# A change to a kernel

A Trainium2 kernel in raw Bass. Each change is traced through the code before it is run; then its result is given, and at the end why.

## The inputs

From the reference program:

~~~python
D_MODEL = 1024
BATCH = 1
SEQ = 256
DEPTH = 2
EPS = 1e-6
ROPE_THETA = 10000.0
N_BRANCH = 3
LRU_WIDTH = 512
LRU_BLOCKS = 8
LRU_BLOCK = LRU_WIDTH // LRU_BLOCKS
LRU_CONV = 4
LRU_C = 8.0
RET_HEADS = 8
RET_DK = 64
RET_DV = 64
RET_CHUNK = 128
MLA_HEADS = 8
MLA_Q_RANK = 384
MLA_KV_RANK = 256
MLA_NOPE = 64
MLA_ROPE = 32
MLA_V = 64
ATTN_BLOCK = 128
D_FF = 2816
FFN_CONV = 3
IN_SIZES = (LRU_WIDTH, LRU_WIDTH,
            RET_HEADS * RET_DK, RET_HEADS * RET_DK, RET_HEADS * RET_DV, RET_HEADS * RET_DV,
            MLA_Q_RANK, MLA_KV_RANK, MLA_ROPE,
            N_BRANCH * D_MODEL)
N_IN = (2 * LRU_WIDTH + 2 * RET_HEADS * RET_DK + 2 * RET_HEADS * RET_DV
        + MLA_Q_RANK + MLA_KV_RANK + MLA_ROPE + N_BRANCH * D_MODEL)
kernel_name = "hybrid_lru_retention_mla_convglu"
~~~

The reference program's inputs, by name, type and shape:

~~~text
x: float32 [1, 256, 1024]
c: float32 [1, 1024]
positions: int32 [1, 256]
ada_w: float32 [2, 1024, 6144]
ada_b: float32 [2, 6144]
mix_pre_g: float32 [2, 1024]
mix_post_g: float32 [2, 1024]
w_in: float32 [2, 1024, 6816]
lru_conv_w: float32 [2, 4, 512]
lru_conv_b: float32 [2, 512]
lru_wa: float32 [2, 8, 64, 64]
lru_ba: float32 [2, 512]
lru_wx: float32 [2, 8, 64, 64]
lru_bx: float32 [2, 512]
lru_lambda: float32 [2, 512]
lru_wo: float32 [2, 512, 1024]
ret_wo: float32 [2, 512, 1024]
mla_q_norm_g: float32 [2, 384]
mla_w_uq: float32 [2, 384, 768]
mla_kv_norm_g: float32 [2, 256]
mla_w_ukv: float32 [2, 256, 1024]
mla_wo: float32 [2, 512, 1024]
w_out: float32 [2, 1024, 1024]
ffn_pre_g: float32 [2, 1024]
ffn_post_g: float32 [2, 1024]
ffn_w_up: float32 [2, 1024, 5632]
ffn_conv_w: float32 [2, 3, 5632]
ffn_conv_b: float32 [2, 5632]
ffn_w_down: float32 [2, 2816, 1024]
~~~

## The kernel

This version passes the check below. Parts that the changes do not touch are left out, as marked.

~~~python
from contextlib import ExitStack
import numpy as np
import concourse.bass as bass
from concourse import mybir
P = 128
F32 = mybir.dt.float32
F32R = mybir.dt.float32r
I32 = mybir.dt.int32
ACT = mybir.ActivationFunctionType
ALU = mybir.AluOpType
AX_X = mybir.AxisListType.X
EPS = 1e-6
ROPE_THETA = 10000.0
LRU_C = 8.0
RING = 3
HEADS = 8
# ... lines 17 to 21 left out
    def at(self, l, k):
        return l * self.n + k
# ... lines 24 to 31 left out
        half = dim // 2
# ... lines 33 to 61 left out
NPAR = 2 * P + 48
def vectors(inputs):
    L = inputs["ada_b"].shape[0]
    packed = np.zeros((P, L, NPAR), np.float32)
# ... lines 66 to 75 left out
def trunk_kernel(nc, A, consts, out):
    L, N_ADA, D = A["ada_rows"].shape
    T = A["x"].shape[1]
    DK = D // P
    TC = T // P
    FF = A["ffn_w_down"].shape[1]
    NFF = FF // P
    W = A["lru_wo"].shape[1]
    WK = W // P
    QR = A["mla_w_uq"].shape[1]
    KVR = A["mla_w_ukv"].shape[1]
    QK, KVK = QR // P, KVR // P
    DQK = A["mla_w_uq"].shape[2] // HEADS
# ... lines 89 to 94 left out
    BW = 256
# ... lines 96 to 100 left out
    J = {}
    def block(name, src, k, cols):
        J[name] = len(mixer_blocks)
# ... lines 104 to 129 left out
    NM = len(mixer_blocks)
    PAIRS = NFF // 2
    NB = NM + 3 * PAIRS
    assert (NM, NB) == (40, 73)
    SLOT, order = [], list(range(RING))
# ... lines 135 to 146 stand in the diff
            return ctx.enter_context(nc.sbuf_tensor(name, shape, dt))
        def sem(name):
            return ctx.enter_context(nc.semaphore(name))
        def sig(name, per_layer):
            return Sig(sem(name), per_layer)
        PS = ctx.enter_context(nc.psum_tensor("banks", [P, 8, 512], F32))
        raw = sb("raw", [P, RING, 2048])
        w_hi = sb("w_hi", [P, RING, 2048], F32R)
        w_lo = sb("w_lo", [P, RING, 2048], F32R)
# ... lines 156 to 172 left out
        sums, part = sb("sums", [P, 2, TC, 2]), sb("part", [P, 2, TC])
# ... lines 174 to 182 left out
        tmp = sb("tmp", [P, 5, T])
# ... lines 184 to 190 left out
        oa_hi, oa_lo = sb("oa_hi", [P, 4, T], F32R), sb("oa_lo", [P, 4, T], F32R)
        ob_hi, ob_lo = sb("ob_hi", [P, 5, T], F32R), sb("ob_lo", [P, 5, T], F32R)
# ... lines 193 to 201 left out
        decay = cst[:, c0:c0 + HEADS * T].rearrange("p (h t) -> p h t", h=HEADS)
        mask = piece(c0 + HEADS * T, 3 * P)
# ... lines 204 to 210 stand in the diff
        NT = 3 * DK
        ADA0 = 2 * DK
        c_in, cst_in, pos_in, x_in, vec_in = (sem(n) for n in ("c_in", "cst_in", "pos_in", "x_in", "vec_in"))
        tables_in = sem("tables_in")
        ada_in = [sem(f"ada_in{i}") for i in range(ADA0 // 2 + 1)]
        cbc_ps, cbc_ev = sem("cbc_ps"), sem("cbc_ev")
        ada0_used, ada0_red, wbd_zero = sem("ada0_used"), sem("ada0_red"), sem("wbd_zero")
        mod0_evac, mod0_ready = sem("mod0_evac"), sem("mod0_ready")
        sig_c, c_ready, pro = sem("sig_c"), sem("c_ready"), sem("pro_dve")
        st_zero = sem("st_zero")
        ang_ready, trig_ready = sem("ang_ready"), sem("trig_ready")
        sp_a, sp_d = sem("sp_act"), sem("sp_dve")
        adw_in = [sem(f"adw_in{i}") for i in range(2)]
        ada_red = sig("ada_red", 2 * NT)
        tick, sp_tick = sem("pool_tick"), sem("sp_tick")
# ... lines 226 to 262 left out
        up_c0, up_c1, up_c = sig("up_c0", 2 * PAIRS), sig("up_c1", 2 * PAIRS), sig("up_c", 2 * PAIRS)
        f_gl, f_t, f_hi, f_lo = (sig(n, PAIRS) for n in ("f_gl", "f_t", "f_hi", "f_lo"))
        out_done = sem("out_done")
        def ada0_buf(t):
            def half(b, i):
                return b[:, 4 * i:4 * i + 4, :].rearrange("p a b -> p (a b)")
            return (raw[:, 1, 0:D], raw[:, 1, D:2 * D], raw[:, 2, 0:D], raw[:, 2, D:2 * D], half(EF, 0), half(EF, 1), half(AB, 0),
                    half(AB, 1), half(CD, 0), half(CD, 1), grow[:], half(h32, 1), adw[:, 0, :], adw[:, 1, :],
                    half(lat, 0), half(tmp, 0))[t]
        ON_PE = (0, 2, 8, 10)
        def ada0_landed(n):
            return (ada_in[n // 2], 32) if n < 14 else (ada_in[n - 7], 16)
# ... lines 275 to 298 stand in the diff
                v = v.rearrange("p (k n) -> p k n", k=QK)
                nope = v[:, :, 0:2 * P].rearrange("p k (h n) -> p k h n", h=4)
                odd, even = (v[:, :, 2 * P + 64 * i:2 * P + 64 * i + 64].rearrange("p k (h n) -> p k h n", h=2) for i in range(2))
            else:
                v = v.rearrange("p (k h n) -> p k h n", k=QK, h=4)
                nope, odd, even = v[:, :, :, 0:64], v[:, :, 1:4:2, 64:DQK], v[:, :, 0:4:2, 64:DQK]
            return [nope, odd, even]
# ... lines 306 to 308 left out
        def ffn_shape(t, slot, kind):
            k = 2 if kind == "down" else DK
            return t[:, slot, :].rearrange("p (k n) -> p k n", k=k)
        blk = ctx.enter_context(nc.Block())
        @blk.sync
        def _(sp):
            sp.dma_start(ccol[:, 0, :], A["c_cols"]).then_inc(c_in, 16)
            sp.dma_start(cst[:, 0:NFIRST], consts[:, 0:NFIRST]).then_inc(cst_in, 16)
            sp.dma_start(x[:], A["x"].rearrange("o (c p) d -> p (o c) d", p=P)).then_inc(x_in, 16)
            for n in range(ADA0):
                row = D * (n % 2) + P * (n // 2)
                src = A["ada_first"][ON_PE.index(n)] if n in ON_PE else A["ada_rows"][0, row:row + P, :]
                sp.dma_start(ada0_buf(n), src).then_inc(ada0_landed(n)[0], 16)
                if n == 3:
# ... lines 323 to 339 stand in the diff
                        sp.wait_ge(wbd_zero, 1)
                        for m, name in enumerate(("lru_wa", "lru_wx")):
                            for b in range(2):
                                blockw = A[name][bass.ds(l, 1)].rearrange("a (i b) h k -> (a b) h i k", b=2)[b]
# ... lines 344 to 362 stand in the diff
                sp.wait_ge(x_ready.s, x_ready.at(L, n + 1))
                sp.dma_start(out_v[:, c, cols], x[:, c, cols]).then_inc(out_done, 16)
            sp.wait_ge(out_done, 32 * TC)
        @blk.gpsimd
        def _(pool):
            pool.sem_inc(lo_ready.s, RING)
            pool.sem_inc(blk_used.s, RING)
# ... lines 370 to 373 left out
            def load(n, slot):
                pool.dma_start(adw[:, slot, :], ada_v[:, bass.ds(n + ADA0, 1), :].rearrange("p a d -> p (a d)")).then_inc(adw_in[slot], 16)
# ... lines 376 to 378 left out
            with pool.Fori(0, TILES // 2 - 1) as it:
                for slot in range(2):
                    pool.wait_ge(ada_red.s, it * 2 + (1 + slot))
# ... lines 382 to 384 left out
        def _(act):
# ... lines 386 to 390 left out
            for i in range(2):
                act.wait_ge(cbc_ps, i + 1)
                A_(cbc[:, 512 * i:512 * i + 512], PS[:, i, :], ACT.Copy).then_inc(cbc_ev, 1)
            act.wait_ge(x_in, 16)
            act.sem_inc(x_ready.s, 2 * TC)
            def sines(first):
                act.wait_ge(ang_ready, 1 + first // 2)
# ... lines 398 to 400 left out
                act.wait_ge(sp_d, 2)
                A_(spt[:, 2], spt[:, 1], ACT.Exp, scale=-1.0).then_inc(sp_a, 1)
# ... lines 403 to 437 stand in the diff
                junk = ((pbuf, ptb) if first else (lat, tmp))[c][:].rearrange("p a b -> p (a b)")[:, 0:512] if first else                     (lat, tmp)[c][:].rearrange("p a b -> p (a b)")[:, cols]
                act.wait_ge(x_ready.s, x_ready.at(l, 2 * n + half + 1))
                A_(junk, x[:, c, cols], ACT.Square, accum_out=sums[:, 0, c, half:half + 1]).then_inc(n_ss.s, 1)
                act.wait_ge(n_ss.s, n_ss.at(l, 2 * n + half + 1))
                if half == 0:
                    A_(part[:, 0, c:c + 1], sums[:, 0, c, 0:1], ACT.Identity, scale=1.0 / D, bias=eps).then_inc(n_pt.s, 1)
                else:
                    act.wait_ge(n_pt.s, n_pt.at(l, n + 1))
                    A_(st[:, 2 + c:3 + c], sums[:, 0, c, 1:2], ACT.Sqrt, scale=1.0 / D, bias=part[:, 0, c:c + 1]).then_inc(n_sq.s, 1)
            def modulate(l, n, c, half):
                cs = slice(P * c, P * c + P)
# ... lines 449 to 454 left out
            def h_high(l, n, c, half):
                cs, ks = slice(P * c, P * c + P), slice(4 * half, 4 * half + 4)
                act.wait_ge(n_ha.s, n_ha.at(l, h_step(l, n, c, half)))
                act.wait_ge(n_hd.s, n_hd.at(l, h_step(l, n, c, half)))
                A_(h_hi[:, ks, cs], h32[:, ks, cs], ACT.Copy).then_inc(n_hi.s, 1)
            def post_square(l, ph, c, half):
# ... lines 461 to 468 left out
                if half == 0:
                    A_(part[:, 1, c:c + 1], sums[:, 1, c, 0:1], ACT.Identity, scale=1.0 / D, bias=eps).then_inc(p_pt.s, 1)
                else:
                    act.wait_ge(p_pt.s, p_pt.at(l, n + 1))
                    A_(st[:, 8 + c:9 + c], sums[:, 1, c, 1:2], ACT.Sqrt, scale=1.0 / D,
                       bias=part[:, 1, c:c + 1]).then_inc(p_sq.s, 1)
# ... lines 475 to 508 left out
            def gate_rows(l, ph, i, bank):
                act.wait_ge(grow_ps.s, grow_ps.at(l, 2 * ph + i + 1))
                A_(grow[:, 512 * i:512 * i + 512], PS[:, bank, :], ACT.Copy).then_inc(grow_ev.s, 1)
            def flat2(t, i):
                return t[:, 2 * i:2 * i + 2, :].rearrange("p a b -> p (a b)")
# ... lines 514 to 530 left out
            for l in range(L):
# ... lines 532 to 664 left out
                def transposed(p):
# ... lines 666 to 668 left out
                    A_(ptb[:], PS[:, 3:5, 0:384], ACT.Copy).then_inc(s_tev.s, 1)
                def attended(c):
                    act.wait_ge(m_tp.s, m_tp.at(l, c + 1))
                    product_done(act, l, J[("gate", 0, 3)])
                    A_(oa_hi[:, :, P * c:P * c + P], PS[:, (3, 4)[c], :].rearrange("p (a b) -> p a b", a=4),
                       ACT.Copy).then_inc(m_ohi.s, 1)
                def lru_high():
                    act.wait_ge(l_o.s, l_o.at(l, 1))
                    A_(ob_hi[:, 0:4, :], EF[:, 4:8, :], ACT.Copy).then_inc(l_ohi.s, 1)
                def merged_hi(i):
# ... lines 679 to 683 left out
                    A_(flat2(ob_hi if i < 2 else oa_hi, i % 2), flat2(h32, i), ACT.Copy, scale=0.5).then_inc(m_hi.s, 1)
# ... lines 685 to 706 left out
                split_block(l, NM - 1)
                act.wait_ge(st_zero, 1)
                A_(st[:, 14:15], st[:, 12:13], ACT.Sqrt)
# ... lines 710 to 716 stand in the diff
                        a = A_(EF[:, 2 * part + b, :], PS[:, 4 + part, T * b:T * b + T], ACT.Identity,
                               scale=par[:, l, bass.ds(i * 2 + col["tap2"] + NFF * (1 - part) + b, 1)],
                               bias=par[:, l, bass.ds(i * 2 + col["ffn_conv_b"] + NFF * (1 - part) + b, 1)])
                    a.then_inc(up_c0.s, 1)
# ... lines 721 to 733 stand in the diff
                split_block(l, NM + 3)
                gelu(0)
# ... lines 736 to 742 stand in the diff
                    conv(i * 2 + 1, 1, i)
                    ffn_split(i, 1)
# ... lines 745 to 757 stand in the diff
                    split_block(l + 1, 0)
                half_end(l, 1, 0)
        @blk.vector
        def _(dve):
# ... lines 762 to 815 left out
            def ada_sum(l, n):
                dve.wait_ge(adw_in[n % 2], (l * NT + n // 2 + 1) * 16)
                V.scalar_tensor_tensor(adw[:, n % 2, :], adw[:, n % 2, :], 1.0, cbc[:], ALU.mult, ALU.mult,
                                       accum_out=mraw[:, n % NT:n % NT + 1]).then_inc(ada_red.s, 1)
            V.memset(st[:, 12:16], 0.0).then_inc(st_zero, 1)
            def split_lo(l, j, dst, whole, hi):
                dve.wait_ge(hi_ready.s, hi_ready.at(l, j + 1))
# ... lines 823 to 831 stand in the diff
                                    r[:, :, P:P + 32].unsqueeze(2).to_broadcast([P, DK, 4, 32]),
                                    h[:, :, P:2 * P].rearrange("p k (q n) -> p k q n", q=4),
# ... lines 834 to 854 stand in the diff
                V.reciprocal(st[:, 4 + c:5 + c], st[:, 2 + c:3 + c]).then_inc(n_rs.s, 1)
                dve.wait_ge(n_rs.s, n_rs.at(l, n + 1))
                V.tensor_scalar(diag[:, c, :], ident, st[:, 4 + c:5 + c], None, ALU.mult).then_inc(n_dg.s, 1)
            def shift_scale(l, ph):
                dve.wait_ge(ada_red.s, l * (2 * NT) + NT * ph)
# ... lines 860 to 864 left out
            def modulate(l, n, c, half):
                cs = slice(P * c, P * c + P)
# ... lines 867 to 872 left out
            def h_low(l, n, c, half):
                cs, ks = slice(P * c, P * c + P), slice(4 * half, 4 * half + 4)
                dve.wait_ge(n_hi.s, n_hi.at(l, h_step(l, n, c, half)))
                V.tensor_tensor(h_lo[:, ks, cs], h32[:, ks, cs], h_hi[:, ks, cs].bitcast(F32), ALU.subtract).then_inc(n_lo.s, 1)
            def gate_column(l, ph):
                dve.wait_ge(ada_red.s, l * (2 * NT) + (NT * ph + DK))
# ... lines 879 to 883 left out
            def gated(l, ph, c, half):
                cols = slice(512 * half, 512 * half + 512)
# ... lines 886 to 888 left out
                V.tensor_tensor(y, PS[:, 2 * c + half, :], grow[:, cols], ALU.mult).then_inc(p_y.s, 1)
            def residual(l, ph, c):
# ... lines 891 to 894 left out
                for half in range(2):
                    cols = slice(512 * half, 512 * half + 512)
# ... lines 897 to 900 left out
            def half_end(l, ph, first):
                last = l == L - 1 and ph == 1
# ... lines 903 to 936 left out
            def flat2(t, i):
                return t[:, 2 * i:2 * i + 2, :].rearrange("p a b -> p (a b)")
# ... lines 939 to 981 left out
            for l in range(L):
                def rope_bank(i):
                    return PS[:, (2, 4, 5, 0)[i], :].rearrange("p (a b) -> p a b", a=2)
                def rope_parts(i):
# ... lines 986 to 988 left out
                    two = tmp[:, 2 * (i % 2):2 * (i % 2) + 2, :]
# ... lines 990 to 1172 left out
                def attended_low(c):
                    dve.wait_ge(m_ohi.s, m_ohi.at(l, c + 1))
                    cs = slice(P * c, P * c + P)
# ... lines 1176 to 1194 left out
                def merged_lo(i):
                    dve.wait_ge(m_hi.s, m_hi.at(l, i + 1))
                    hi, lo = (ob_hi, ob_lo) if i < 2 else (oa_hi, oa_lo)
# ... lines 1198 to 1232 left out
                def conv(n, part, i, first=False):
                    dve.wait_ge(up_c0.s, up_c0.at(l, n + 1))
                    for tap in (1, 0):
                        d = 2 - tap
                        for b in range(2):
                            v = V.scalar_tensor_tensor(
                                EF[:, 2 * part + b, d:T], PS[:, 4 + part, T * b:T * b + T - d],
                                par[:, l, bass.ds(i * 2 + col[f"tap{tap}"] + NFF * (1 - part) + b, 1)],
                                EF[:, 2 * part + b, d:T], ALU.mult, ALU.add)
                        if tap == 1:
                            v.then_inc(up_c1.s, 1)
                            dve.wait_ge(up_c1.s, up_c1.at(l, n + 1))
                        else:
                            v.then_inc(up_c.s, 1)
                def hidden(i):
# ... lines 1248 to 1258 stand in the diff
                ada_sum(l, NT + 1)
                conv(0, 0, 0, first=True)
                split_block(l, NM + 3)
                ada_sum(l, NT + 2)
# ... lines 1263 to 1267 left out
                def ffn_sum(i, b):
                    dve.wait_ge(adw_in[b], i * 16 + ((l * NT + NT // 2 + 2) * 16))
                    V.scalar_tensor_tensor(adw[:, b, :], adw[:, b, :], 1.0, cbc[:], ALU.mult, ALU.mult,
                                           accum_out=mraw[:, bass.ds(i * 2 + (2 + b), 1)]).then_inc(ada_red.s, 1)
                def pair(i, with_sums):
# ... lines 1273 to 1279 left out
                    ffn_split(i, 2)
                    hidden_lo(i)
                    if with_sums:
                        ffn_sum(i, 1)
# ... lines 1284 to 1301 stand in the diff
            MM = nc.tensor.matmul
            def mm3(ps, w_pair, a_pair, first, last, weights_move=False):
                (wh, wl), (ah, al) = w_pair, a_pair
                for n, (w, a) in enumerate(((wh, al), (wl, ah), (wh, ah))):
                    lhs, rhs = (a, w) if weights_move else (w, a)
                    ins = MM(ps, lhs, rhs, start=first and n == 0, stop=last and n == 2)
                return ins
            pe.wait_ge(cst_in, 16)
            def flat2(t, i):
                return t[:, 2 * i:2 * i + 2, :].rearrange("p a b -> p (a b)")
            def to_features(l, n, c):
                pe.wait_ge(n_dg.s, n_dg.at(l, n + 1))
                for half in range(2):
                    for k in range(4):
                        kk = 4 * half + k
# ... lines 1317 to 1319 left out
            def gate_rows(l, ph, i, bank):
                pe.wait_ge(gcol_ready.s, gcol_ready.at(l, ph + 1))
                for k in range(4):
                    g = gcol[:, 4 * i + k:4 * i + k + 1].to_broadcast([P, P])
                    ins = MM(PS[:, bank, P * k:P * k + P], g, ident, start=True, stop=True)
                ins.then_inc(grow_ps.s, 1)
# ... lines 1326 to 1333 stand in the diff
                return h_hi[:, k, cs], h_lo[:, k, cs]
# ... lines 1335 to 1343 stand in the diff
                                  (wh[:, k, P * b:P * b + P], wl[:, k, P * b:P * b + P]), h_pair(k), k == 0, k == DK - 1)
                ins.then_inc(blk_used.s, 1)
# ... lines 1346 to 1366 left out
            for l in range(L):
                def v_product(c, i):
# ... lines 1369 to 1375 stand in the diff
                                  kk == 0, kk == DK - 1, weights_move=True)
                    if c == 1:
                        ins.then_inc(blk_used.s, 1)
# ... lines 1379 to 1391 left out
                def rotate(i):
# ... lines 1393 to 1397 left out
                    MM(PS[:, (2, 4, 5, 0)[i], :], rot_r, flat2(tmp, i % 2), start=True, stop=True).then_inc(rot_ps.s, 1)
# ... lines 1399 to 1474 left out
                ret_score(6)
                ret_score(7)
# ... lines 1477 to 1483 stand in the diff
                        pe.wait_ge(lg_ev.s, lg_ev.at(l, 1))
                    for t in range(3):
                        ps = PS[:, (2, 6)[i], T * t:T * t + T] if t < 2 else PS[:, 4, T * i:T * i + T]
                        cols = slice(P * t, P * t + P)
# ... lines 1488 to 1491 left out
                    ins.then_inc(blk_used.s, 1)
# ... lines 1493 to 1497 left out
                MM(PS[:, 5, :], center, flat2(tmp, 0), start=True, stop=True).then_inc(ry_ps.s, 1)
                uq(1)
                pe.wait_ge(ry_ev.s, ry_ev.at(l, 2))
# ... lines 1501 to 1507 stand in the diff
                        t = 2 * i + b
                        for k in range(KVK):
                            ins = mm3(PS[:, (2, 6)[i], T * b:T * b + T], (wh[:, k, 0, P * t:P * t + P], wl[:, k, 0, P * t:P * t + P]),
# ... lines 1511 to 1534 left out
                for c in range(TC):
                    pe.wait_ge(uk_ev.s, uk_ev.at(l, c + 1))
                    for k in range(KVK):
                        cs = slice(P * c, P * c + P)
                        ins = mm3(PS[:, (2, 6)[c], :], (wh[:, k, 1, :], wl[:, k, 1, :]),
                                  (ob_hi[:, QK + k, cs], ob_lo[:, QK + k, cs]), k == 0, k == KVK - 1, weights_move=True)
                    ins.then_inc(uv_ps.s if c == 0 else blk_used.s, 1)
# ... lines 1542 to 1559 left out
                def mla_av(p):
                    pe.wait_ge(s_tev.s, s_tev.at(l, p + 1))
                    v = CD[:, 4:8, :].rearrange("p (c a) b -> p c (a b)", c=2)
                    for h in (2 * p, 2 * p + 1):
                        pt, cols = ptb[:, h % 2, :], slice(64 * h, 64 * h + 64)
# ... lines 1565 to 1573 left out
                    ins.then_inc(m_tp.s, 1)
                def merge_y(b, i, wj):
# ... lines 1576 to 1582 stand in the diff
                        for k in range(WK):
                            ins = mm3(PS[:, 0, T * t:T * t + T], (wh[:, k, cols], wl[:, k, cols]), (oh[:, k, :], ol[:, k, :]),
                                      k == 0, k == WK - 1)
                    return ins
                def merge_gate(m):
                    gj = J[("gate", m // 4, m % 4)]
# ... lines 1589 to 1595 stand in the diff
                                      (wh[:, k, P * t:P * t + P], wl[:, k, P * t:P * t + P]), h_pair(k), k == 0, k == DK - 1)
                    ins.then_inc(blk_used.s if m % 2 == 0 else mg_ps.s, 1)
                def merge_product(m):
                    b, i = m // 4, m % 4
                    wj = J[("wo", b, i // 2)]
# ... lines 1601 to 1603 left out
                    if i % 2 == 0:
                        ready(l, wj)
                        merge_y(b, i, wj).then_inc(my_ps.s, 1)
                    else:
                        merge_y(b, i, wj).then_inc(blk_used.s, 2)
# ... lines 1609 to 1638 left out
                    merge_gate(m)
                    merge_product(m)
# ... lines 1641 to 1647 stand in the diff
                        for k in range(2):
                            kk = 2 * (i % 2) + k
                            ins = mm3(PS[:, 2 * c + half, :], (wh[:, k, ns], wl[:, k, ns]), (hi[:, kk, cs], lo[:, kk, cs]),
# ... lines 1651 to 1653 left out
                    if c == 1:
                        ins.then_inc(blk_used.s, 1)
# ... lines 1656 to 1663 left out
                def up_proj(n, part, slot, j_done):
                    pe.wait_ge(lo_ready.s, lo_ready.at(l, j_done))
                    wh, wl = ffn_shape(w_hi, slot, "up"), ffn_shape(w_lo, slot, "up")
                    for b in range(2):
                        for k in range(DK):
# ... lines 1669 to 1685 stand in the diff
                    if c == 1:
                        ins.then_inc(blk_used.s, 1)
                to_features(l, 3, 1)
# ... lines 1689 to 1697 stand in the diff
                    pe.wait_ge(up_c.s, up_c.at(l, i * 2))
                    up_proj(i * 2 + 1, 1, s_u, i * 3 + (RING + NM + 1))
                def pair(i, first):
                    up_pair(i)
# ... lines 1702 to 1718 stand in the diff
    return nc
_INS = ["x", "positions", "w_in", "lru_wa", "lru_wx", "lru_wo", "ret_wo", "mla_w_uq", "mla_w_ukv", "mla_wo", "w_out",
        "ffn_w_up", "ffn_w_down"]
# ... lines 1722 to 1742 left out
~~~

## The check

Each version is built for the chip and then run in the instruction-level simulator with its race detector on. The run must end, and the outputs must be finite and agree with the reference within bounds. A version can fail by a data race, a semaphore race, a deadlock, NaN or inf, wrong values, a read of memory that it has not written, or a refusal by the build. The simulator fills memory that was never written with NaN and refuses most reads of bytes that still belong to an earlier tile.

## Change 1, to the kernel above

~~~diff
--- before.py
+++ after.py
@@ -135,12 +135,17 @@
     for j in range(NB):
         SLOT.append(order.pop(1 if j in (J[("k", 0)], J[("lx", 0)]) else 0))
         order.append(SLOT[j])
-    assert SLOT[-RING:] == SLOT[:RING] == list(range(RING))
+    END = NB - 5
+    for j, like in ((END, 7), (END + 1, 6), (END + 2, 8), (END + 3, 7), (END + 4, 6)):
+        SLOT[j] = SLOT[NB - 3 - like]
+    assert SLOT[:RING] == list(range(RING)) and SLOT[-RING:] == [1, 2, 0]
     NTH = [SLOT[:j].count(SLOT[j]) for j in range(NB)]
     USES = [SLOT.count(s) for s in range(RING)]
     def previous(j):
         before = [b for b in range(j) if SLOT[b] == SLOT[j]]
-        return before[-1] if before else max(b for b in range(NB) if SLOT[b] == SLOT[j]) - NB
+        return before[-1] if before else max(b for b in range(NB) if SLOT[b] == (SLOT[j] + 1) % RING) - NB
+    def at_slot(l, j):
+        return (SLOT[j] + l) % RING
     ctx = ExitStack()
     with ctx:
         def sb(name, shape, dt=F32):
@@ -204,7 +209,7 @@
         col = {**COL, "-8sp": P + 120, "8sp": P + 124}
         def PC(l, name, i=0, n=1):
             return par[:, l, col[name] + i:col[name] + i + n]
-        raw_in = [sig(f"raw_in{s}", 16 * USES[s]) for s in range(RING)]
+        raw_in = [sem(f"raw_in{s}") for s in range(RING)]
         hi_ready = sig("hi_ready", NB)
         lo_ready = sig("lo_ready", NB)
         blk_used = sig("blk_used", NB)
@@ -275,24 +280,30 @@
         ACT_BANK, DVE_BANK = ((4, 5), (0, 1)), ((6, 7), (3, 2))
         def h_step(l, n, c, half):
             return 2 * half + c + 1 if l == 0 and n < 2 else 2 * n + half + 1
-        def slot_in(j):
-            return raw_in[SLOT[j]]
+        def hidden_tile(i):
+            hi, lo, n = (ob_hi, ob_lo, 0) if i is PAIRS - 1 else (oa_hi, oa_lo, 2) if i is PAIRS - 2 else (oa_hi, oa_lo, 0)
+            return [t[:, n:n + 2, :].rearrange("p a b -> p (a b)") for t in (hi, lo)]
+        def slot_in(l, j):
+            return raw_in[at_slot(l, j)]
+        def landed(l, j, more=0):
+            earlier = sum(USES[(at_slot(l, j) - l0) % RING] for l0 in range(l))
+            return slot_in(l, j), more + 16 * (earlier + NTH[j] + 1)
         def product_done(eng, l, j):
             eng.wait_ge(blk_used.s, blk_used.at(l, RING + j + 1))
         def gate_bank(m):
             return 4 if m == 0 else (6, 5)[m % 2]
-        def block_shape(t, j):
+        def block_shape(t, l, j):
             _, k, cols = mixer_blocks[j]
-            return t[:, SLOT[j], 0:k * cols].rearrange("p (k n) -> p k n", k=k)
-        def kv_parts(t, j, packed):
-            v = t[:, SLOT[j], :].bitcast(F32) if packed == "read" else t[:, SLOT[j], :]
+            return t[:, at_slot(l, j), 0:k * cols].rearrange("p (k n) -> p k n", k=k)
+        def kv_parts(t, l, j, packed):
+            v = t[:, at_slot(l, j), :].bitcast(F32) if packed == "read" else t[:, at_slot(l, j), :]
             if packed:
                 v = v.rearrange("p (k two h n) -> p k two h n", k=KVK, two=2, h=HEADS)
                 return [v[:, :, i] for i in range(2)]
             v = v.rearrange("p (k h two n) -> p k h two n", k=KVK, two=2, h=HEADS)
             return [v[:, :, :, i] for i in range(2)]
-        def uq_parts(t, j, packed):
-            v = t[:, SLOT[j], 0:QK * 4 * DQK]
+        def uq_parts(t, l, j, packed):
+            v = t[:, at_slot(l, j), 0:QK * 4 * DQK]
             if packed == "read":
                 v = v.bitcast(F32)
             if packed:
@@ -323,17 +334,18 @@
                     sp.dma_start(par[:], A["vectors"]).then_inc(vec_in, 16)
                 if n == 7:
                     j, (src, k, cols) = 0, mixer_blocks[0]
-                    sp.dma_start(block_shape(raw, j), src(0)).then_inc(slot_in(j).s, 16)
+                    sp.dma_start(block_shape(raw, 0, j), src(0)).then_inc(slot_in(0, j), 16)
             for l in range(L):
                 for j, (src, k, cols) in enumerate(mixer_blocks):
                     if l == 0 and j == 0:
                         continue
-                    sp.wait_ge(lo_ready.s, lo_ready.at(l, RING + previous(j) + 1))
+                    if l > 0 or previous(j) >= 0:
+                        sp.wait_ge(lo_ready.s, lo_ready.at(l, RING + previous(j) + 1))
                     if l == 0 and j in (1, 2):
                         sp.wait_ge(ada0_used, j)
                         sp.wait_ge(ada0_red, j)
                     sp.sem_inc(sp_tick, 1)
-                    sp.dma_start(block_shape(raw, j), src(l)).then_inc(slot_in(j).s, 16)
+                    sp.dma_start(block_shape(raw, l, j), src(l)).then_inc(slot_in(l, j), 16)
                     if l == 0 and j == 2:
                         sp.dma_start(pos_i, A["positions"][0, :].partition_broadcast(P)).then_inc(pos_in, 16)
                     if j == 4:
@@ -344,19 +356,26 @@
                                 sp.dma_start(wbd[64 * b:64 * b + 64, m, :, 64 * b:64 * b + 64], blockw).then_inc(wbd_in.s, 16)
                 def up(l, c0, n):
                     return A["ffn_w_up"][bass.ds(l, 1)].rearrange("a (k p) n -> p (a k) n", p=P)[:, :, bass.ds(c0, n)]
-                def load(j_wait, slot, kind, src):
+                def load(j_wait, j, kind, src):
                     sp.wait_ge(lo_ready.s, lo_ready.at(l, j_wait))
                     sp.sem_inc(sp_tick, 1)
-                    sp.dma_start(ffn_shape(raw, slot, kind), src).then_inc(raw_in[slot].s, 16)
-                load(NM + 1, SLOT[NM], "up", up(l, FF, BW))
-                load(NM + 2, SLOT[NM + 1], "up", up(l, 0, BW))
-                with sp.Fori(1, PAIRS) as i:
-                    load(3 * i + NM, SLOT[NM + 2], "up", up(l, i * BW + FF, BW))
-                    load(3 * i + NM + 1, SLOT[NM + 3], "up", up(l, i * BW, BW))
-                    down = A["ffn_w_down"][bass.ds(l, 1)].rearrange("a (k p) n -> p (a k) n", p=P)
-                    load(3 * i + NM + 2, SLOT[NM + 4], "down", down[:, bass.ds(2 * i - 2, 2), :])
+                    sp.dma_start(ffn_shape(raw, at_slot(l, j), kind), src).then_inc(slot_in(l, j), 16)
+                def load_last(j, kind, src):
+                    load(RING + previous(j) + 1, j, kind, src)
                 down = A["ffn_w_down"][bass.ds(l, 1)].rearrange("a (k p) n -> p (a k) n", p=P)
-                load(NB, SLOT[NB - 1], "down", down[:, 2 * PAIRS - 2:2 * PAIRS, :])
+                load(NM + 1, NM, "up", up(l, FF, BW))
+                load(NM + 2, NM + 1, "up", up(l, 0, BW))
+                with sp.Fori(1, PAIRS - 2) as i:
+                    load(3 * i + NM, NM + 2, "up", up(l, i * BW + FF, BW))
+                    load(3 * i + NM + 1, NM + 3, "up", up(l, i * BW, BW))
+                    down_i = A["ffn_w_down"][bass.ds(l, 1)].rearrange("a (k p) n -> p (a k) n", p=P)
+                    load(3 * i + NM + 2, NM + 4, "down", down_i[:, bass.ds(2 * i - 2, 2), :])
+                for j, i in ((END - 2, PAIRS - 2), (END, PAIRS - 1)):
+                    load_last(j, "up", up(l, i * BW + FF, BW))
+                    load_last(j + 1, "up", up(l, i * BW, BW))
+                for d in range(3):
+                    i = PAIRS - 3 + d
+                    load_last(END + 2 + d, "down", down[:, 2 * i:2 * i + 2, :])
             out_v = out.rearrange("o (c p) d -> p (o c) d", p=P)
             for n in range(2 * TC):
                 c, cols = n // 2, slice(512 * (n % 2), 512 * (n % 2) + 512)
@@ -403,35 +422,38 @@
             def softplus_log():
                 act.wait_ge(sp_d, 3)
                 A_(spt[:, 4], spt[:, 3], ACT.Ln).then_inc(sp_a, 1)
+            def slot_free(l, j):
+                if l > 0 or previous(j) >= 0:
+                    act.wait_ge(blk_used.s, blk_used.at(l, RING + previous(j) + 1))
             def split_hi(l, j, dst, src):
-                act.wait_ge(slot_in(j).s, slot_in(j).at(l, 16 * (NTH[j] + 1)))
-                act.wait_ge(blk_used.s, blk_used.at(l, RING + previous(j) + 1))
+                act.wait_ge(*landed(l, j))
+                slot_free(l, j)
                 A_(dst, src, ACT.Copy).then_inc(hi_ready.s, 1)
             def split_block(l, j):
                 if j == J[("c", 2)]:
-                    r = block_shape(raw, j)
-                    d = w_hi[:, SLOT[j], :].rearrange("p (k n) -> p k n", k=DK)
-                    act.wait_ge(slot_in(j).s, slot_in(j).at(l, 16 * (NTH[j] + 1)))
-                    act.wait_ge(blk_used.s, blk_used.at(l, RING + previous(j) + 1))
+                    r = block_shape(raw, l, j)
+                    d = w_hi[:, at_slot(l, j), :].rearrange("p (k n) -> p k n", k=DK)
+                    act.wait_ge(*landed(l, j))
+                    slot_free(l, j)
                     A_(d[:, :, 0:P], r[:, :, 0:P], ACT.Copy)
                     A_(d[:, :, P:2 * P].rearrange("p k (q n) -> p k q n", q=4),
                        r[:, :, P:P + 32].unsqueeze(2).to_broadcast([P, DK, 4, 32]), ACT.Copy).then_inc(hi_ready.s, 1)
                 elif j == J[("ukv", 0)]:
-                    act.wait_ge(slot_in(j).s, slot_in(j).at(l, 16 * (NTH[j] + 1)))
-                    act.wait_ge(blk_used.s, blk_used.at(l, RING + previous(j) + 1))
-                    for d, r in zip(kv_parts(w_hi, j, True), kv_parts(raw, j, False)):
+                    act.wait_ge(*landed(l, j))
+                    slot_free(l, j)
+                    for d, r in zip(kv_parts(w_hi, l, j, True), kv_parts(raw, l, j, False)):
                         a = A_(d, r, ACT.Copy)
                     a.then_inc(hi_ready.s, 1)
                 elif j in (J[("uq", 0)], J[("uq", 1)]):
-                    act.wait_ge(slot_in(j).s, slot_in(j).at(l, 16 * (NTH[j] + 1)))
-                    act.wait_ge(blk_used.s, blk_used.at(l, RING + previous(j) + 1))
-                    for d, r in zip(uq_parts(w_hi, j, True), uq_parts(raw, j, False)):
+                    act.wait_ge(*landed(l, j))
+                    slot_free(l, j)
+                    for d, r in zip(uq_parts(w_hi, l, j, True), uq_parts(raw, l, j, False)):
                         a = A_(d, r, ACT.Copy)
                     a.then_inc(hi_ready.s, 1)
                 elif j < NM:
-                    split_hi(l, j, block_shape(w_hi, j), block_shape(raw, j))
+                    split_hi(l, j, block_shape(w_hi, l, j), block_shape(raw, l, j))
                 else:
-                    split_hi(l, j, w_hi[:, SLOT[j], :], raw[:, SLOT[j], :])
+                    split_hi(l, j, w_hi[:, at_slot(l, j), :], raw[:, at_slot(l, j), :])
             def square(l, n, c, half):
                 cols = slice(512 * half, 512 * half + 512)
                 first = l == 0 and n < 2
@@ -710,7 +732,7 @@
                 split_block(l, NM)
                 half_end(l, 0, NM)
                 def conv(n, part, i, first=False):
-                    product_done(act, l, NM + part if first else i * 3 + (NM - 1 + part))
+                    product_done(act, l, NM + part if first else END + part if i is PAIRS - 1 else i * 3 + (NM - 1 + part))
                     if not first:
                         act.wait_ge(f_t.s, f_t.at(l, i))
                     for b in range(2):
@@ -721,13 +743,13 @@
                 def gelu(i):
                     act.wait_ge(up_c.s, up_c.at(l, i * 2 + 1))
                     A_(flat2(EF, 0), flat2(EF, 0), ACT.Gelu_apprx_tanh).then_inc(f_gl.s, 1)
-                def hidden_hi(i, half=0):
+                def hidden_hi(i):
                     act.wait_ge(f_t.s, f_t.at(l, i + 1))
-                    A_(flat2(oa_hi, half), flat2(tmp, 0), ACT.Copy).then_inc(f_hi.s, 1)
+                    A_(hidden_tile(i)[0], flat2(tmp, 0), ACT.Copy).then_inc(f_hi.s, 1)
                 def ffn_split(i, part):
-                    slot = SLOT[NM + 2 + part]
+                    slot = at_slot(l, NM + 2 + part)
                     j = i * 3 + (NM + 2 + part)
-                    act.wait_ge(raw_in[slot].s, raw_in[slot].at(l, i * 16 + 16 * (NTH[NM + 2 + part] + 1)))
+                    act.wait_ge(*landed(l, NM + 2 + part, i * 16))
                     act.wait_ge(blk_used.s, blk_used.at(l, j + 1))
                     A_(w_hi[:, slot, :], raw[:, slot, :], ACT.Copy).then_inc(hi_ready.s, 1)
                 conv(0, 0, 0, first=True)
@@ -736,7 +758,7 @@
                 conv(1, 1, 0, first=True)
                 split_block(l, NM + 4)
                 hidden_hi(0)
-                with act.Fori(1, PAIRS - 1) as i:
+                with act.Fori(1, PAIRS - 3) as i:
                     conv(i * 2, 0, i)
                     ffn_split(i, 0)
                     gelu(i)
@@ -745,13 +767,30 @@
                     ffn_split(i, 2)
                     product_done(act, l, i * 3 + (NM + 1))
                     hidden_hi(i)
-                i = PAIRS - 1
-                gate_rows(l, 1, 0, 6)
+                i = PAIRS - 3
                 conv(i * 2, 0, i)
-                ffn_split(i, 0)
+                split_block(l, END - 2)
                 gelu(i)
                 conv(i * 2 + 1, 1, i)
-                hidden_hi(i, 1)
+                split_block(l, END - 1)
+                product_done(act, l, i * 3 + (NM + 1))
+                hidden_hi(i)
+                i = PAIRS - 2
+                conv(i * 2, 0, i)
+                split_block(l, END)
+                gelu(i)
+                conv(i * 2 + 1, 1, i)
+                split_block(l, END + 1)
+                split_block(l, END + 2)
+                hidden_hi(i)
+                gate_rows(l, 1, 0, 6)
+                i = PAIRS - 1
+                conv(i * 2, 0, i)
+                split_block(l, END + 3)
+                gelu(i)
+                conv(i * 2 + 1, 1, i)
+                split_block(l, END + 4)
+                hidden_hi(i)
                 gate_rows(l, 1, 1, 6)
                 A_(st[:, 14:15], st[:, 12:13], ACT.Sqrt)
                 if l + 1 < L:
@@ -823,9 +862,9 @@
                 V.tensor_tensor(dst, whole, hi, ALU.subtract).then_inc(lo_ready.s, 1)
             def split_block(l, j):
                 if j == J[("c", 2)]:
-                    r = block_shape(raw, j)
-                    h = w_hi[:, SLOT[j], :].bitcast(F32).rearrange("p (k n) -> p k n", k=DK)
-                    d = w_lo[:, SLOT[j], :].rearrange("p (k n) -> p k n", k=DK)
+                    r = block_shape(raw, l, j)
+                    h = w_hi[:, at_slot(l, j), :].bitcast(F32).rearrange("p (k n) -> p k n", k=DK)
+                    d = w_lo[:, at_slot(l, j), :].rearrange("p (k n) -> p k n", k=DK)
                     dve.wait_ge(hi_ready.s, hi_ready.at(l, j + 1))
                     V.tensor_tensor(d[:, :, 0:P], r[:, :, 0:P], h[:, :, 0:P], ALU.subtract)
                     V.tensor_tensor(d[:, :, P:2 * P].rearrange("p k (q n) -> p k q n", q=4),
@@ -834,21 +873,21 @@
                                     ALU.subtract).then_inc(lo_ready.s, 1)
                 elif j == J[("ukv", 0)]:
                     dve.wait_ge(hi_ready.s, hi_ready.at(l, j + 1))
-                    for d, r, h in zip(kv_parts(w_lo, j, True), kv_parts(raw, j, False), kv_parts(w_hi, j, "read")):
+                    for d, r, h in zip(kv_parts(w_lo, l, j, True), kv_parts(raw, l, j, False), kv_parts(w_hi, l, j, "read")):
                         v = V.tensor_tensor(d, r, h, ALU.subtract)
                     v.then_inc(lo_ready.s, 1)
                 elif j in (J[("uq", 0)], J[("uq", 1)]):
                     dve.wait_ge(hi_ready.s, hi_ready.at(l, j + 1))
-                    for d, r, h in zip(uq_parts(w_lo, j, True), uq_parts(raw, j, False), uq_parts(w_hi, j, "read")):
+                    for d, r, h in zip(uq_parts(w_lo, l, j, True), uq_parts(raw, l, j, False), uq_parts(w_hi, l, j, "read")):
                         v = V.tensor_tensor(d, r, h, ALU.subtract)
                     v.then_inc(lo_ready.s, 1)
                 elif j < NM:
                     _, k, cols = mixer_blocks[j]
                     n = k * cols
-                    s = SLOT[j]
+                    s = at_slot(l, j)
                     split_lo(l, j, w_lo[:, s, 0:n], raw[:, s, 0:n], w_hi[:, s, 0:n].bitcast(F32))
                 else:
-                    s = SLOT[j]
+                    s = at_slot(l, j)
                     split_lo(l, j, w_lo[:, s, :], raw[:, s, :], w_hi[:, s, :].bitcast(F32))
             def inverse_rms(l, n, c):
                 dve.wait_ge(n_sq.s, n_sq.at(l, n + 1))
@@ -1248,11 +1287,12 @@
                     dve.wait_ge(f_gl.s, f_gl.at(l, i + 1))
                     dve.wait_ge(up_c.s, up_c.at(l, i * 2 + 2))
                     V.tensor_tensor(flat2(tmp, 0), flat2(EF, 1), flat2(EF, 0), ALU.mult).then_inc(f_t.s, 1)
-                def hidden_lo(i, half=0):
+                def hidden_lo(i):
                     dve.wait_ge(f_hi.s, f_hi.at(l, i + 1))
-                    V.tensor_tensor(flat2(oa_lo, half), flat2(tmp, 0), flat2(oa_hi, half).bitcast(F32), ALU.subtract).then_inc(f_lo.s, 1)
+                    hi, lo = hidden_tile(i)
+                    V.tensor_tensor(lo, flat2(tmp, 0), hi.bitcast(F32), ALU.subtract).then_inc(f_lo.s, 1)
                 def ffn_split(i, part):
-                    slot = SLOT[NM + 2 + part]
+                    slot = at_slot(l, NM + 2 + part)
                     dve.wait_ge(hi_ready.s, hi_ready.at(l, i * 3 + (NM + 3 + part)))
                     V.tensor_tensor(w_lo[:, slot, :], raw[:, slot, :], w_hi[:, slot, :].bitcast(F32), ALU.subtract).then_inc(lo_ready.s, 1)
                 ada_sum(l, NT)
@@ -1284,18 +1324,37 @@
                 with dve.Fori(1, 3) as i:
                     pair(i, True)
                 gate_column(l, 1)
-                with dve.Fori(3, PAIRS - 1) as i:
+                with dve.Fori(3, PAIRS - 3) as i:
                     pair(i, l + 1 < L)
+                def last_sums(first, last):
+                    if l + 1 < L:
+                        for n in range(2 * NT + first, 2 * NT + last):
+                            ada_sum(l, n)
+                i = PAIRS - 3
+                conv(i * 2, 0, i)
+                split_block(l, END - 2)
+                last_sums(-6, -5)
+                conv(i * 2 + 1, 1, i)
+                split_block(l, END - 1)
+                hidden(i)
+                hidden_lo(i)
+                last_sums(-5, -3)
+                i = PAIRS - 2
+                conv(i * 2, 0, i)
+                split_block(l, END)
+                conv(i * 2 + 1, 1, i)
+                split_block(l, END + 1)
+                hidden(i)
+                hidden_lo(i)
+                split_block(l, END + 2)
                 i = PAIRS - 1
                 conv(i * 2, 0, i)
-                ffn_split(i, 0)
-                if l + 1 < L:
-                    ada_sum(l, 2 * NT - 2)
+                split_block(l, END + 3)
                 conv(i * 2 + 1, 1, i)
                 hidden(i)
-                hidden_lo(i, 1)
-                if l + 1 < L:
-                    ada_sum(l, 2 * NT - 1)
+                hidden_lo(i)
+                split_block(l, END + 4)
+                last_sums(-3, 0)
                 half_end(l, 1, 0)
         @blk.tensor
         def _(pe):
@@ -1326,8 +1385,8 @@
             def keep_going(bank, count):
                 for _ in range(count):
                     MM(PS[:, bank, 0:2 * P], ident, cst[:, 0:2 * P], start=True, stop=True)
-            def weights(j):
-                return block_shape(w_hi, j), block_shape(w_lo, j)
+            def weights(l, j):
+                return block_shape(w_hi, l, j), block_shape(w_lo, l, j)
             def ready(l, j):
                 pe.wait_ge(lo_ready.s, lo_ready.at(l, RING + j + 1))
             def h_pair(k, cs=slice(0, T)):
@@ -1335,9 +1394,9 @@
             def two_tiles(l, j, bank):
                 ready(l, j)
                 if j == J[("c", 2)]:
-                    wh, wl = (t[:, SLOT[j], :].rearrange("p (k n) -> p k n", k=DK) for t in (w_hi, w_lo))
+                    wh, wl = (t[:, at_slot(l, j), :].rearrange("p (k n) -> p k n", k=DK) for t in (w_hi, w_lo))
                 else:
-                    wh, wl = weights(j)
+                    wh, wl = weights(l, j)
                 for b in range(2):
                     for k in range(DK):
                         ins = mm3(PS[:, bank, T * b:T * b + T],
@@ -1369,7 +1428,7 @@
                     j = J[("v", i)]
                     ready(l, j)
                     pe.wait_ge(n_lo.s, n_lo.at(l, h_step(l, c, c, i)))
-                    wh, wl = weights(j)
+                    wh, wl = weights(l, j)
                     for k in range(4):
                         kk = 4 * i + k
                         ins = mm3(PS[:, (6, 3)[c], :], (wh[:, k, :], wl[:, k, :]), h_pair(kk, slice(P * c, P * c + P)),
@@ -1477,7 +1536,7 @@
                 def uq(i):
                     j = J[("uq", i)]
                     ready(l, j)
-                    wh, wl = weights(j)
+                    wh, wl = weights(l, j)
                     sg = (g_ev, lg_ev)[i]
                     pe.wait_ge(sg.s, sg.at(l, 2))
                     if i == 0:
@@ -1501,7 +1560,7 @@
                 MM(PS[:, 0, :], center, flat2(tmp, 1), start=True, stop=True).then_inc(ry_ps.s, 1)
                 j = J[("ukv", 0)]
                 ready(l, j)
-                wh, wl = (t[:, SLOT[j], :].rearrange("p (k two n) -> p k two n", k=KVK, two=2) for t in (w_hi, w_lo))
+                wh, wl = (t[:, at_slot(l, j), :].rearrange("p (k two n) -> p k two n", k=KVK, two=2) for t in (w_hi, w_lo))
                 def uk(i):
                     pe.wait_ge(uq_ev.s, uq_ev.at(l, i + 1))
                     for b in range(2):
@@ -1576,7 +1635,7 @@
                     m = 4 * b + i
                     if m >= 1:
                         pe.wait_ge(mg_y.s, mg_y.at(l, m))
-                    wh, wl = weights(wj)
+                    wh, wl = weights(l, wj)
                     oh, ol = ((oa_hi, oa_lo), (ob_hi, ob_lo), (oa_hi, oa_lo))[b]
                     for t in range(2):
                         cols = slice(P * (2 * (i % 2) + t), P * (2 * (i % 2) + t) + P)
@@ -1589,7 +1648,7 @@
                     ready(l, gj)
                     sg, n = ((qt, 1), (r_o, 1), (uv_ev, 2), (mg_th, 2))[m] if m < 4 else (mg_th, m - 1)
                     pe.wait_ge(sg.s, sg.at(l, n))
-                    wh, wl = weights(gj)
+                    wh, wl = weights(l, gj)
                     for t in range(2):
                         for k in range(DK):
                             ins = mm3(PS[:, gate_bank(m), T * t:T * t + T],
@@ -1641,7 +1700,7 @@
                 pe.wait_ge(m_acc.s, m_acc.at(l, 12))
                 def out_proj(i, c):
                     hi, lo = (ob_hi, ob_lo) if i < 2 else (oa_hi, oa_lo)
-                    wh, wl = weights(J[("out", i)])
+                    wh, wl = weights(l, J[("out", i)])
                     cs = slice(P * c, P * c + P)
                     for half in range(2):
                         ns = slice(512 * half, 512 * half + 512)
@@ -1669,17 +1728,17 @@
                             ins = mm3(PS[:, 4 + part, T * b:T * b + T],
                                       (wh[:, k, P * b:P * b + P], wl[:, k, P * b:P * b + P]), h_pair(k), k == 0, k == DK - 1)
                     ins.then_inc(blk_used.s, 1)
-                def down_proj(i, slot, j_done, first, last, c, pair_half=0):
+                def down_proj(i, slot, j_done, first, last, c):
                     if c == 0:
                         pe.wait_ge(lo_ready.s, lo_ready.at(l, j_done))
                         pe.wait_ge(f_lo.s, f_lo.at(l, i + 1))
                     wh, wl = ffn_shape(w_hi, slot, "down"), ffn_shape(w_lo, slot, "down")
-                    cs = slice(P * c, P * c + P)
+                    hi, lo = hidden_tile(i)
                     for half in range(2):
                         ns = slice(512 * half, 512 * half + 512)
                         for k in range(2):
-                            kk = 2 * pair_half + k
-                            ins = mm3(PS[:, 2 * c + half, :], (wh[:, k, ns], wl[:, k, ns]), (oa_hi[:, kk, cs], oa_lo[:, kk, cs]),
+                            cs = slice(T * k + P * c, T * k + P * c + P)
+                            ins = mm3(PS[:, 2 * c + half, :], (wh[:, k, ns], wl[:, k, ns]), (hi[:, cs], lo[:, cs]),
                                       first and k == 0, last and k == 1, weights_move=True)
                         if last and (c, half) != (1, 1):
                             ins.then_inc(y_ps.s, 1)
@@ -1689,9 +1748,9 @@
                 pe.wait_ge(n_lo.s, n_lo.at(l, 6))
                 keep_going(4, 3)
                 pe.wait_ge(n_lo.s, n_lo.at(l, 8))
-                s_g, s_u, s_d = SLOT[NM + 2], SLOT[NM + 3], SLOT[NM + 4]
-                up_proj(0, 0, SLOT[NM], RING + NM + 1)
-                up_proj(1, 1, SLOT[NM + 1], RING + NM + 2)
+                s_g, s_u, s_d = (at_slot(l, NM + 2 + part) for part in range(3))
+                up_proj(0, 0, at_slot(l, NM), RING + NM + 1)
+                up_proj(1, 1, at_slot(l, NM + 1), RING + NM + 2)
                 def up_pair(i):
                     pe.wait_ge(up_c.s, up_c.at(l, i * 2 - 1))
                     up_proj(i * 2, 0, s_g, i * 3 + (RING + NM))
@@ -1702,17 +1761,25 @@
                     for c in range(TC):
                         down_proj(i - 1, s_d, i * 3 + (RING + NM + 2), first, False, c)
                 pair(1, True)
-                with pe.Fori(2, PAIRS - 1) as i:
+                with pe.Fori(2, PAIRS - 2) as i:
                     pair(i, False)
+                up_pair(PAIRS - 2)
                 i = PAIRS - 1
+                pe.wait_ge(up_c.s, up_c.at(l, i * 2 - 1))
                 gate_rows(l, 1, 0, 6)
-                up_pair(i)
+                up_proj(i * 2, 0, s_g, RING + END + 1)
+                pe.wait_ge(up_c.s, up_c.at(l, i * 2))
+                up_proj(i * 2 + 1, 1, s_u, RING + END + 2)
                 pe.wait_ge(grow_ev.s, grow_ev.at(l, 3))
                 gate_rows(l, 1, 1, 6)
-                for c in range(TC):
-                    down_proj(i - 1, s_d, i * 3 + (RING + NM + 2), False, False, c)
-                for c in range(TC):
-                    down_proj(i, SLOT[NB - 1], RING + NB, False, True, c, 1)
+                def last_down(d, c):
+                    down_proj(PAIRS - 3 + d, at_slot(l, END + 2 + d), RING + END + 3 + d, False, d == 2, c)
+                last_down(0, 0)
+                last_down(1, 0)
+                last_down(0, 1)
+                last_down(2, 0)
+                last_down(1, 1)
+                last_down(2, 1)
                 if l + 1 < L:
                     to_features(l + 1, 0, 0)
                     keep_going(0, 4)
~~~

### Trace

1. Hunks in order.
- `SLOT`: last five blocks reassigned, `previous` crosses layers through `(SLOT[j] + 1) % RING`, new `at_slot`.
- `raw_in`: `Sig` becomes a plain semaphore.
- New `hidden_tile`, `slot_in(l, j)` and `landed`; shape helpers take `l`.
- SP: first-use wait guarded; FFN loop stops at `PAIRS - 2`, tail loads unrolled.
- ACT: `slot_free`, `landed` and a new tail.
- DVE: same slots, tail unrolled, `last_sums` replaces two sums.
- PE: `weights(l, j)`, `down_proj` reads `hidden_tile`, tail products interleave over banks 0-3 and `gate_rows` uses bank 6.

2. Slots. NB=73, NM=40, PAIRS=11, END=68. The old assert gave `SLOT[70:73]` = 0,1,2, and the tail has period three, so SLOT[62]=1, 63=2, 64=0, 65=1, 66=2, 67=0. New values are 68→SLOT[63]=2, 69→SLOT[64]=0, 70→SLOT[62]=1, 71→2, 72→0. The assert `[1, 2, 0]` holds. Blocks 66,67 are up pair 9; 68,69 are up pair 10; 70,71,72 are down 8,9,10. Pair 10 therefore sits in slots 2 and 0, which are `s_g` and `s_u`.

3. Layer crossing. Is the previous user of a slot right at l=1? Block 0 has at_slot 1; in layer 0 the last block with SLOT 1 is 70, giving `previous` = -3. Block 1 (physical 2) gives 71, so -2; block 2 (physical 0) gives 72, so -1. `blk_used.at(1, 1)` is 74 = 3 + 71, which is block 70 finished. This is exact.

4. `landed`. For physical slot p, layer l0 used `USES[(p - l0) % 3]` times; adding NTH+1 and multiplying by 16 gives the absolute count. In `ffn_split`, block 42+part+3i is the i-th later use of its slot, and `i * 16` matches for i=1, 4 and 7 (blocks 63, 64, 65 at i=7). Successive loads of one slot wait for the earlier block's `lo_ready`, which follows its landing, so two DMAs never fill one count together.

5. SP tail. 66 waits on previous 63, 67 on 64, 68 on 66, 69 on 67, 70 on 65, 71 on 68, 72 on 69, each as `RING + previous + 1`. `lo_ready` follows DVE's read, and that followed `hi_ready`, so both readers of `raw` are finished. Down columns 16:18, 18:20 and 20:22 lie within 22.

6. Count order. ACT splits 66,67,68,69,70,71,72. DVE splits 66,67 then 68,69,70, then 71, then 72. PE finishes 66,67,68,69, then `last_down(0, 1)`=70, `(1, 1)`=71, `(2, 1)`=72. All three counters name blocks in the same order, so no threshold stands for a different block.

7. Could the tail lock up? PE `up_pair(9)` needs `up_c` 17 and 18 and lo of 66, 67. ACT split 68 needs product 66; its `conv(18)` already waits for that. PE then waits `up_c` 19, issues `gate_rows` 0, and does 68 after DVE's `split_block(l, END)`. DVE split 69 needs ACT's split 69, after product 67 and `conv(19)`. ACT's `hidden_hi(9)` needs `f_t` 10, which DVE gives after split 69. ACT then reads bank 6, `grow_ev` reaches 3, and PE proceeds. Block 71 needs product 68, already issued; block 72 needs product 69, likewise. DVE's `hidden_lo(10)` waits for ACT's `hidden_hi(10)`, which comes after ACT's split 72, itself not dependent on DVE's split 72. The chain has no cycle.

8. Hidden tiles. i=8 writes `oa[0:2]` after `product_done` of 3·8+41=65, which is down 7. i=9 uses `oa[2:4]`, i=10 uses `ob[0:2]`; their last printed readers, `out_proj`, precede FFN products that ACT has waited for. `i is PAIRS - 1` is a small-integer identity and is false for a loop register. `down_proj` columns T·k+P·c reach 512, the flat width. `f_lo` 9, 10, 11 guard the three reads.

9. `tmp` and EF. DVE's `hidden(10)` rewrites `tmp` after `hidden_lo(9)`, which waited for ACT's read through `f_hi`. ACT's `conv(20)` overwrites EF after `f_t` 10. Closed.

10. PSUM. Banks 0,1 gather (0,0),(1,0),(2,0); banks 2,3 gather (0,1),(1,1),(2,1). `y_ps` fires only for d=2, when that bank's sum is complete, and `blk_used` serves the last half. Start is set only in `pair(1, True)`, so no later matmul clears written-bits; each half has its own bank. The Trainium skill's PSUM page says matmuls complete in program order, so the increments follow their data. DVE may read banks 0,1 while PE writes 2,3, which are separate banks.

11. Sums. `pair` with i=1..7 covers columns 4 to 17 of `mraw`; `last_sums` covers 42, then 43-44, then 45-47, columns 18 to 23. Each waits on the parity slot's `adw_in`. The total per layer stays 2·NT.

12. Does the removed first-layer wait matter? Pool adds 3 to `lo_ready`, then 3 to `blk_used`; ACT formerly waited for `blk_used` ≥ 1 before block 0, and now does not. Can `lo_ready` ≥ 4 be met without Pool? DVE can split only blocks 0,1,2 before ACT's block 3 requires `blk_used` ≥ 4, so DVE alone reaches 3. PE needs 4, so Pool's increment is required. Likewise PE alone can give `blk_used` 3 at most before block 3 must be split. Every threshold still implies both contributions. Pool's and DVE's increments are now unordered in the printed lines; Pool's left-out lines may order them. This leaves a residual semaphore-race risk, but no wait that the wrong increments can satisfy.

13. `raw` in layer 0: slots 1 and 2 hold `ada0_buf`; the waits on `ada0_used` and `ada0_red` remain for j=1,2, and block 0 uses slot 0. Closed.

14. Weighing. Slots, counts, tiles and banks agree. The riskiest new access is the write of block 71 into slot 2 while the tail products run; `slot_free` with previous 68 closes it. The dropped initial waits are the main doubt, since they only loosen an ordering whose thresholds still hold. The forecast is a pass.

Verdict before the run: it passes the check (chance of passing: 76 in 100).

### Result

The version passed the check. It also gave the right result on a Trainium2 chip.

## Why change 1 passed

A near version failed with a semaphore race:

~~~text
SemaphoreRace: Activation (I-1125) waits for semaphore $100 raw_in0 >= 400, which can be met by SP (I-264) (incremented it to 400) and also by SP (I-267) (incremented it to 416): on hardware the wait may pass after either.
~~~

From that version to this one:

~~~diff
--- before.py
+++ after.py
@@ -210,5 +210,5 @@
         def PC(l, name, i=0, n=1):
             return par[:, l, col[name] + i:col[name] + i + n]
-        raw_in = [sig(f"raw_in{s}", 16 * USES[s]) for s in range(RING)]
+        raw_in = [sem(f"raw_in{s}") for s in range(RING)]
         hi_ready = sig("hi_ready", NB)
         lo_ready = sig("lo_ready", NB)
@@ -284,6 +284,9 @@
             hi, lo, n = (ob_hi, ob_lo, 0) if i is PAIRS - 1 else (oa_hi, oa_lo, 2) if i is PAIRS - 2 else (oa_hi, oa_lo, 0)
             return [t[:, n:n + 2, :].rearrange("p a b -> p (a b)") for t in (hi, lo)]
-        def slot_in(j):
-            return raw_in[SLOT[j]]
+        def slot_in(l, j):
+            return raw_in[at_slot(l, j)]
+        def landed(l, j, more=0):
+            earlier = sum(USES[(at_slot(l, j) - l0) % RING] for l0 in range(l))
+            return slot_in(l, j), more + 16 * (earlier + NTH[j] + 1)
         def product_done(eng, l, j):
             eng.wait_ge(blk_used.s, blk_used.at(l, RING + j + 1))
@@ -332,5 +335,5 @@
                 if n == 7:
                     j, (src, k, cols) = 0, mixer_blocks[0]
-                    sp.dma_start(block_shape(raw, 0, j), src(0)).then_inc(slot_in(j).s, 16)
+                    sp.dma_start(block_shape(raw, 0, j), src(0)).then_inc(slot_in(0, j), 16)
             for l in range(L):
                 for j, (src, k, cols) in enumerate(mixer_blocks):
@@ -343,5 +346,5 @@
                         sp.wait_ge(ada0_red, j)
                     sp.sem_inc(sp_tick, 1)
-                    sp.dma_start(block_shape(raw, l, j), src(l)).then_inc(slot_in(j).s, 16)
+                    sp.dma_start(block_shape(raw, l, j), src(l)).then_inc(slot_in(l, j), 16)
                     if l == 0 and j == 2:
                         sp.dma_start(pos_i, A["positions"][0, :].partition_broadcast(P)).then_inc(pos_in, 16)
@@ -357,5 +360,5 @@
                     sp.wait_ge(lo_ready.s, lo_ready.at(l, j_wait))
                     sp.sem_inc(sp_tick, 1)
-                    sp.dma_start(ffn_shape(raw, at_slot(l, j), kind), src).then_inc(raw_in[SLOT[j]].s, 16)
+                    sp.dma_start(ffn_shape(raw, at_slot(l, j), kind), src).then_inc(slot_in(l, j), 16)
                 def load_last(j, kind, src):
                     load(RING + previous(j) + 1, j, kind, src)
@@ -424,5 +427,5 @@
                     act.wait_ge(blk_used.s, blk_used.at(l, RING + previous(j) + 1))
             def split_hi(l, j, dst, src):
-                act.wait_ge(slot_in(j).s, slot_in(j).at(l, 16 * (NTH[j] + 1)))
+                act.wait_ge(*landed(l, j))
                 slot_free(l, j)
                 A_(dst, src, ACT.Copy).then_inc(hi_ready.s, 1)
@@ -431,5 +434,5 @@
                     r = block_shape(raw, l, j)
                     d = w_hi[:, at_slot(l, j), :].rearrange("p (k n) -> p k n", k=DK)
-                    act.wait_ge(slot_in(j).s, slot_in(j).at(l, 16 * (NTH[j] + 1)))
+                    act.wait_ge(*landed(l, j))
                     slot_free(l, j)
                     A_(d[:, :, 0:P], r[:, :, 0:P], ACT.Copy)
@@ -437,5 +440,5 @@
                        r[:, :, P:P + 32].unsqueeze(2).to_broadcast([P, DK, 4, 32]), ACT.Copy).then_inc(hi_ready.s, 1)
                 elif j == J[("ukv", 0)]:
-                    act.wait_ge(slot_in(j).s, slot_in(j).at(l, 16 * (NTH[j] + 1)))
+                    act.wait_ge(*landed(l, j))
                     slot_free(l, j)
                     for d, r in zip(kv_parts(w_hi, l, j, True), kv_parts(raw, l, j, False)):
@@ -443,5 +446,5 @@
                     a.then_inc(hi_ready.s, 1)
                 elif j in (J[("uq", 0)], J[("uq", 1)]):
-                    act.wait_ge(slot_in(j).s, slot_in(j).at(l, 16 * (NTH[j] + 1)))
+                    act.wait_ge(*landed(l, j))
                     slot_free(l, j)
                     for d, r in zip(uq_parts(w_hi, l, j, True), uq_parts(raw, l, j, False)):
@@ -747,6 +750,5 @@
                     slot = at_slot(l, NM + 2 + part)
                     j = i * 3 + (NM + 2 + part)
-                    landed = slot_in(NM + 2 + part)
-                    act.wait_ge(landed.s, landed.at(l, i * 16 + 16 * (NTH[NM + 2 + part] + 1)))
+                    act.wait_ge(*landed(l, NM + 2 + part, i * 16))
                     act.wait_ge(blk_used.s, blk_used.at(l, j + 1))
                     A_(w_hi[:, slot, :], raw[:, slot, :], ACT.Copy).then_inc(hi_ready.s, 1)
~~~

The place most easily broken is the count on `raw_in`. After the change a block's buffer moves by one slot per layer: `(SLOT[j] + l) % RING`. The count must follow the physical slot, and the slots are not used equally often per layer. Two lines keep it right: `slot_in(l, j)` returns `raw_in[at_slot(l, j)]`, and `landed` adds `USES[(at_slot(l, j) - l0) % RING]` for each earlier layer `l0`. The n-th load of a physical slot is thus the n-th increment of its semaphore, and that load is issued only after `lo_ready` of the slot's previous block, which followed that block's landing.

The near version moved the data with `at_slot` but incremented and awaited `raw_in[SLOT[j]]`. Across the layer boundary, consecutive increments of one semaphore then belonged to different buffers, and the `lo_ready` wait for one buffer did not show that the semaphore's earlier load had landed. The message shows it: `raw_in0 >= 400` can be met by SP (I-264), which brought it to 400, or by SP (I-267), which brought it to 416. The message does not name the blocks; the layer boundary is the likely place. The deciding rule is the message's, and the DMA page agrees: two DMAs in flight sharing one semaphore can pass a wait before the first has landed.

The trace in hindsight. Step 4 decided it: "Successive loads of one slot wait for the earlier block's `lo_ready`, which follows its landing, so two DMAs never fill one count together." Step 3 supplies the cross-layer previous block.

False in step 10: "Start is set only in `pair(1, True)`". `up_proj` and `gate_rows` also start groups, in banks 4, 5 and 6; the claim is true only of the down products in banks 0-3. Step 11's "The total per layer stays 2·NT" is also too broad: in the last layer `pair(i, l + 1 < L)` for i from 3 and `last_sums` leave their sums out, so the total holds only where `l + 1 < L`.

Step 8 rests partly on left-out lines for the last readers of `ob`, and step 12 on the left-out lines after Pool's two `sem_inc`. The pass settles, for the simulator, step 12's doubt about the dropped first-layer waits; the chip's right result is a separate run.

To carry over. When buffers rotate between layers, check that each DMA semaphore and its running count follow the physical buffer, so that the wait which frees the buffer also shows the previous increment of that semaphore has landed.
